# Fused normalised gated linear recurrence, S5 state-space branch and output projections

A Trainium2 kernel in Tile, and a series of changes to it. Each change is traced through the code, then its result is given.

The kernel takes 2048 tokens of width 1024 in four blocks of 512. The `phase_a_*` functions normalise a block with ScalarE squares and a VectorE scale, transpose it on TensorE and store it as a float32r high part `hhi` and remainder `hlo`. `Job` objects then stream weight columns through `dma_w` and `split_w`, accumulate matmuls in `psg` banks and hand each result to a `fin` function, while background generators prepare the next block. Recurrence units and `s5_run` produce intermediates that pass through DRAM tiles such as `ya_d` and `ys_d`, and a last loop over blocks applies the gates and projections. Tile's semaphores order accesses in traced order, the tags of each pool bound how many tiles are live, and deferred VectorE work waits in `rest_` until `settle()` traces it.

## The inputs

The reference program's inputs, by name, type and shape:

~~~text
x: float32 [1, 2048, 1024]
norm_g: float32 [1, 1024]
w_in: float32 [1, 1024, 7296]
mu_shift: float32 [1, 3200]
w0: float32 [1, 1024]
w_up: float32 [1, 64, 1024]
a0: float32 [1, 1024]
a_up: float32 [1, 64, 1024]
k_k: float32 [1, 1024]
k_a: float32 [1, 1024]
r_k: float32 [1, 16, 64]
lnx_g: float32 [1, 1024]
lnx_b: float32 [1, 1024]
lam_re: float32 [1, 32, 64]
lam_im: float32 [1, 32, 64]
log_dt: float32 [1, 32]
b_re: float32 [1, 32, 64, 16]
b_im: float32 [1, 32, 64, 16]
c_re: float32 [1, 32, 16, 64]
c_im: float32 [1, 32, 16, 64]
d_skip: float32 [1, 32, 16]
w_glu: float32 [1, 512, 1024]
b_glu: float32 [1, 1024]
p_a: float32 [1, 1024, 1024]
p_b: float32 [1, 512, 1024]
w_out: float32 [1, 1024, 1024]
final_g: float32 [1024]
~~~

## The kernel

This version passes the check below. Parts that the changes do not touch are left out, as marked.

~~~python
import math
from itertools import chain
from contextlib import ExitStack
import concourse.bass as bass
import concourse.tile as tile
from concourse import mybir
from concourse._compat import with_exitstack
from concourse.masks import make_identity
F32 = mybir.dt.float32
F32R = mybir.dt.float32r
AF = mybir.ActivationFunctionType
ALU = mybir.AluOpType
PSUM = bass.MemoryType.PSUM
DRAM = bass.MemoryType.DRAM
P = 128
T = 2048
D = 1024
NP = 8
TB = 512
NTB = T // TB
C = 64
NC = TB // C
G = 32
GB = 4
SC = 8
NCH = T // SC
EH = math.exp(-0.5)
MAGIC = 12582912.0
SKIP = ()
SOLVE = 6
GAP = 4
LAG = 4
KEEP = 1
SG0 = 4
SG1 = 24
NE0 = 2
ALT = 2
LAG2 = 5
YJ = 28
P1 = 13
P2 = 21
PRO = 1.3
OFF = 2
DOUBLE = (1, 9, 15, 21)
# ... lines 45 to 50 left out
class Woven:
    def __init__(self, eng):
        self.eng, self.chain, self.due = eng, iter(()), 0
    def step(self):
        if self.due and next(self.chain, 0) == 0:
            self.due = 0
        self.due = max(self.due - 1, 0)
    def catch_up(self, left=0):
        while self.due > left:
            self.step()
    def __getattr__(self, name):
        f = getattr(self.eng, name)
        def call(*a, **kw):
            r = f(*a, **kw)
            self.step()
            return r
        return call
# ... lines 68 to 99 left out
):
# ... lines 101 to 107 left out
    const = ctx.enter_context(tc.tile_pool(name="const", bufs=1))
    wp = ctx.enter_context(tc.tile_pool(name="wp", bufs=2))
    psg = ctx.enter_context(tc.tile_pool(name="psg", bufs=2, space=PSUM))
    psm = ctx.enter_context(tc.tile_pool(name="psm", bufs=3, space=PSUM))
    dram = ctx.enter_context(tc.tile_pool(name="dram", bufs=1, space=DRAM))
    def dtile(name, shape):
        return dram.tile(shape, F32, tag=name, name=name)
    ya_d = [dtile(f"ya_d{i}", [D, TB]) for i in range(NTB)]
    sa_d = [dtile(f"sa_d{i}", [D, TB]) for i in range(NTB)]
    sb_d = [dtile(f"sb_d{i}", [D, TB]) for i in range(NTB)]
# ... lines 118 to 122 left out
    def ctile(name, shape, dt=F32):
        return const.tile(shape, dt, tag=name, name=name)
# ... lines 125 to 127 left out
    ones = wp.tile([P, 4, P], F32, tag="raw", name="ones")[:, 0, :]
    pool.memset(ones, 0.0)
    for i in range(2):
        pool.memset(ones[64 * i:64 * i + 64, 64 * i:64 * i + 64], 1.0)
    dve.scalar_tensor_tensor(out=cen, in0=ones, scalar=-1.0 / 64, in1=ident, op0=ALU.mult, op1=ALU.add)
    amask = ctile("amask", [P, 2, C])
    pool.memset(amask, 1.0)
    for i in range(2):
        for j in range(2):
# ... lines 137 to 140 left out
            )
    smask = ctile("smask", [P, NC, C])
    pool.memset(smask, 1.0)
    pool.memset(smask[:, :, 0:1], 0.0)
# ... lines 145 to 151 left out
    def params():
        rows = wp.tile([P, 2, P], F32, tag="lraw", bufs=1, name="prows")
        prows, nrows = rows[0:93, 0, :], rows[0:8, 1, :]
        sp.dma_start(out=nrows, in_=norm_g[0].rearrange("(n p) -> n p", p=P))
        yield
        o = 0
        for src, n in ((mu_shift, 25), (w0, 8), (a0, 8), (k_k, 8), (k_a, 8), (r_k, 8), (lnx_g, 8), (lnx_b, 8), (d_skip, 4), (b_glu, 8)):
            s = src[0]
            if len(s.shape) == 2:
                s = s.rearrange("a b -> (a b)")
            sp.dma_start(out=prows[o:o + n, :], in_=s.rearrange("(n p) -> n p", p=P))
            o += n
        yield
        pps = psm.tile([P, 512], F32, tag="m", name="pps")
        pe.transpose(pps[:, 93:101], nrows, ident[0:8, 0:8])
        dve.tensor_copy(prm[:, 93:101], pps[:, 93:101])
        yield
        pps = psm.tile([P, 512], F32, tag="m", name="pps1")
        pe.transpose(pps[:, 0:93], prows, ident[0:93, 0:93])
        dve.tensor_copy(prm[:, 0:93], pps[:, 0:93])
        dve.tensor_scalar(out=pd[:, 0:25], in0=prm[:, 0:25], scalar1=-1.0, scalar2=1.0, op0=ALU.mult, op1=ALU.add)
        dve.tensor_scalar(out=pd[:, 25:41], in0=prm[:, 25:41], scalar1=0.5, scalar2=None, op0=ALU.mult)
        dve.tensor_scalar(out=pd[:, 41:49], in0=prm[:, 49:57], scalar1=0.5, scalar2=None, op0=ALU.mult)
        dve.tensor_scalar(out=pd[:, 49:57], in0=prm[:, 49:57], scalar1=-0.5, scalar2=1.0, op0=ALU.mult, op1=ALU.add)
        dve.tensor_scalar(out=pd2[:, 41:49], in0=prm[:, 41:49], scalar1=0.5, scalar2=None, op0=ALU.mult)
        dve.tensor_scalar(out=pd2[:, 49:57], in0=prm[:, 41:49], scalar1=-1.0, scalar2=None, op0=ALU.mult)
        dve.tensor_scalar(out=pd[:, 57:65], in0=prm[:, 85:93], scalar1=0.5, scalar2=None, op0=ALU.mult)
        yield
    def mu(i):
        return prm[:, i:i + 1]
    def omm(i):
        return pd[:, i:i + 1]
    def col(base, i, tl=None):
        tl = prm if tl is None else tl
        return tl[:, base + i:base + i + 1]
    def dma_w(src, nk, name, alt=False):
        raws = []
        for a in range(0, nk, 4):
            if a and alt:
                raw = hp.tile([P, 4, P], F32, tag="xa", name=f"raw_{name}_{a}")
            else:
                raw = wp.tile([P, 4, P], F32, tag="raw", name=f"raw_{name}_{a}")
            pool.dma_start(out=raw, in_=src[a * P:(a + 4) * P, :].rearrange("(k p) c -> p k c", p=P))
            raws.append(raw)
        return raws
    rest_ = []
    def split_later(hi, lo, src):
        act.copy(hi, src)
        rest_.append(lambda: dve.tensor_tensor(out=lo, in0=src, in1=hi.bitcast(F32), op=ALU.subtract))
    def split_w(raw, name, later=False):
        hi = wp.tile([P, 4, P], F32R, tag="whi", bufs=3, name=f"whi_{name}")
        lo = wp.tile([P, 4, P], F32R, tag="wlo", bufs=3, name=f"wlo_{name}")
        (split_later if later else split)(hi, lo, raw)
        return hi, lo
    def load_w(src, nk, name):
        return [split_w(raw, f"{name}_{i}") for i, raw in enumerate(dma_w(src, nk, name))]
    def gemm_g(ps, w, xs, nk, n=2):
        xhi, xlo = xs
        for k in range(nk):
# ... lines 211 to 214 left out
            if k % n == n - 1:
                yield 3 * n
    def gemm(ps, w, xs, nk):
        for _ in gemm_g(ps, w, xs, nk):
            pass
    def split(hi, lo, src, scale=None):
        if scale is None:
            act.copy(hi, src)
            dve.tensor_tensor(out=lo, in0=src, in1=hi.bitcast(F32), op=ALU.subtract)
        else:
            act.activation(out=hi, in_=src, func=AF.Copy, scale=scale)
            dve.scalar_tensor_tensor(out=lo, in0=src, scalar=scale, in1=hi.bitcast(F32), op0=ALU.mult, op1=ALU.subtract)
    phr = ctx.enter_context(ExitStack())
    hp = phr.enter_context(tc.tile_pool(name="hp", bufs=2, side="right"))
    phz = ctx.enter_context(ExitStack())
    zp = phz.enter_context(tc.tile_pool(name="zp", bufs=3, side="right"))
    gp = phz.enter_context(tc.tile_pool(name="gp", bufs=2, side="right"))
    ph1 = ExitStack()
    if True:
        one = ph1.enter_context(tc.tile_pool(name="one", bufs=1))
        phu = ExitStack()
        u1 = phu.enter_context(tc.tile_pool(name="u1", bufs=1, side="right"))
        sm = ph1.enter_context(tc.tile_pool(name="sm", bufs=3))
        pst = phu.enter_context(tc.tile_pool(name="pst", bufs=2, space=PSUM))
        pso = phu.enter_context(tc.tile_pool(name="pso", bufs=1, space=PSUM))
        drx = ph1.enter_context(tc.tile_pool(name="drx", bufs=2, space=DRAM))
        carry = one.tile([P, 25], F32, tag="carry", name="carry")
        pool.memset(carry, 0.0)
        phup = ExitStack()
        up = phup.enter_context(tc.tile_pool(name="up", bufs=2))
        ust = up.tile([P, NP, C], F32, tag="ust", bufs=1, name="ust")
        pool.memset(ust, 0.0)
        HS = (slice(0, 64), slice(64, 128))
        def drain(g):
            for _ in g:
                pass
        selr = one.tile([P, 32], F32, tag="selr", name="selr")
# ... lines 252 to 254 left out
        onec = one.tile([P, 2], F32, tag="onec", name="onec")
# ... lines 256 to 258 left out
        def c3(t):
            return t.rearrange("p (c t) -> p c t", t=C)
        H, XW, XA, Z, GT, U = {}, {}, {}, {}, {}, {}
        def scaled(ss, xs):
            for xq in xs:
                dve.tensor_scalar(out=xq, in0=xq, scalar1=ss[:, 0:1], scalar2=None, op0=ALU.mult)
        def rstd(ss):
            dve.tensor_tensor(out=ss[:, 0:1], in0=ss[:, 0:1], in1=ss[:, 1:2], op=ALU.add)
            dve.tensor_scalar(out=ss[:, 0:1], in0=ss[:, 0:1], scalar1=1.0 / D, scalar2=1e-6, op0=ALU.mult, op1=ALU.add)
            pool.tensor_tensor(out=ss[:, 0:1], in0=ss[:, 0:1], in1=mhalf, op=ALU.pow)
        def turn(tb, j, q, xq):
            hhi, hlo = H[tb]
            ps = psm.tile([P, 4, P], F32, tag="m", name=f"tps_{tb}_{j}_{q}")
            for i in range(4):
                pe.transpose(ps[:, i, :], xq[:, i * P:(i + 1) * P], ident)
            for i in range(4):
                k = 4 * q + i
                hi, lo = hhi[:, k, j * P:(j + 1) * P], hlo[:, k, j * P:(j + 1) * P]
                act.activation(out=hi, in_=ps[:, i, :], func=AF.Copy, scale=col(93, k))
                rest_.append(lambda hi=hi, lo=lo, src=ps[:, i, :], k=k: dve.scalar_tensor_tensor(out=lo, in0=src, scalar=col(93, k), in1=hi.bitcast(F32), op0=ALU.mult, op1=ALU.subtract))
        def new_h(tb):
            H[tb] = tuple(hp.tile([P, 8, TB], F32R, tag=t_, name=f"{t_}{tb}") for t_ in ("hhi", "hlo"))
        def phase_a_early(tb, first):
            new_h(tb)
            xs, sss = {}, {}
            def load(j):
                for q in range(2):
                    xs[j, q] = zp.tile([P, TB], F32, tag="rk"[q], name=f"x_{tb}_{j}_{q}")
                    sp.dma_start(out=xs[j, q], in_=x[tb * TB + j * P:tb * TB + (j + 1) * P, 512 * q:512 * q + 512])
            def front(j):
                ss = sss[j] = sm.tile([P, 2], F32, tag="ss", name=f"ss_{tb}_{j}")
                for q in range(2):
                    junk = zp.tile([P, TB], F32, tag="v", bufs=4, name=f"junk_{tb}_{j}_{q}")
                    act.activation(out=junk, in_=xs[j, q], func=AF.Square, accum_out=ss[:, q:q + 1])
                rstd(ss)
            NJ = TB // P
            load(0)
            par = params()
            next(par)
            load(1)
            load(2)
            next(par)
            first.dma()
            front(0)
            front(1)
            scaled(sss[0], (xs[0, 0], xs[0, 1]))
            next(par)
            for j in range(NJ):
                if j == 2:
                    first.split(1)
                    drain(par)
                if j + 1 < NJ:
                    scaled(sss[j + 1], (xs[j + 1, 0], xs[j + 1, 1]))
                if j + 2 < NJ:
                    front(j + 2)
                for q in range(2):
                    turn(tb, j, q, xs[j, q])
                    settle()
                if j + 3 < NJ:
                    load(j + 3)
                for q in range(2):
                    load_x(1, j, q)
        XL = {}
        def load_x(tb, j, q):
            if tb < NTB and j < TB // P:
                t0 = tb * TB + j * P
                if tb == 1 and j < 3:
                    pl, tag = u1, ("tha", "G", "kh", "eG", "y", "ysq")[2 * j + q]
                else:
                    pl, tag = gp, "xh"
                XL[tb, j, q] = pl.tile([P, TB], F32, tag=tag, name=f"x_{tb}_{j}_{q}")
                (sp if tb == 1 else pool).dma_start(out=XL[tb, j, q], in_=x[t0:t0 + P, 512 * q:512 * q + 512])
        SS = {}
        def square(tb, j, q):
            if tb == NTB:
                return None
            if q == 0:
                SS[tb, j] = sm.tile([P, 2], F32, tag="ss", name=f"ss_{tb}_{j}")
            ss = SS[tb, j]
            junk = psm.tile([P, 512], F32, tag="m", name=f"junk_{tb}_{j}_{q}")
            act.activation(out=junk, in_=XL[tb, j, q], func=AF.Square, accum_out=ss[:, q:q + 1])
            return ss
        def phase_a_second(tb):
            new_h(tb)
            def front(j):
                if j < TB // P:
                    for q in range(2):
                        ss = square(tb, j, q)
                    rstd(ss)
                    return ss
            ss = front(0)
            yield
            for j in range(TB // P):
                scaled(ss, (XL[tb, j, 0], XL[tb, j, 1]))
                yield
                yield
                turn(tb, j, 0, XL.pop((tb, j, 0)))
                yield
                turn(tb, j, 1, XL.pop((tb, j, 1)))
                ss = front(j + 1)
                yield
        def phase_a_late(tb):
            new_h(tb)
            if (tb, 0, 0) not in XL:
                for q in range(2):
                    load_x(tb, 0, q)
                yield
                yield
            if (tb, 0) not in SS:
                square(tb, 0, 0)
            for j in range(TB // P):
                nxt = (tb, j + 1) if j + 1 < TB // P else (tb + 1 if tb > 1 else NTB, 0)
                ss = square(tb, j, 1)
                rstd(ss)
                yield
                scaled(ss, (XL[tb, j, 0], XL[tb, j, 1]))
                yield
                for q in range(2):
                    turn(tb, j, q, XL.pop((tb, j, q)))
                    load_x(*nxt, q)
                    yield
                square(*nxt, 0)
                yield
        def shift(ps, dst, ci):
            act.activation(out=dst, in_=ps, func=AF.Copy, scale=omm(ci))
            def rest():
                dve.scalar_tensor_tensor(out=dst[:, 1:TB], in0=ps[:, 0:TB - 1], scalar=mu(ci), in1=dst[:, 1:TB], op0=ALU.mult, op1=ALU.add)
                dve.scalar_tensor_tensor(out=dst[:, 0:1], in0=carry[:, ci:ci + 1], scalar=mu(ci), in1=dst[:, 0:1], op0=ALU.mult, op1=ALU.add)
                act.copy(carry[:, ci:ci + 1], ps[:, TB - 1:TB])
            rest_.append(rest)
        late = []
        YA, YL = set(), set()
        DONE = dict(r=0, v=0)
        units = [(p, tb) for half in range(2) for p in range(NP) for tb in (2 * half, 2 * half + 1)]
        NU = len(units)
        def flush():
            for _ in range(len(late)):
                late.pop(0)()
        def settle():
            for _ in range(len(rest_)):
                rest_.pop(0)()
        class Job:
            def __init__(self, src, tbs, name, fin):
                self.src, self.tbs, self.name, self.fin = src, tbs, name, fin
                self.raws, self.w, self.bg, self.end, self.pre, self.need = None, [], None, None, None, None
                self.alt = self.early = False
            def dma(self):
                if self.raws is None:
                    self.raws = dma_w(self.src, 8, self.name, self.alt)
                    if self.pre and self.early:
                        self.pre()
                        self.pre = None
            def split(self, i):
                self.dma()
                while len(self.w) <= i:
                    self.w.append(split_w(self.raws[len(self.w)], f"{self.name}_{len(self.w)}", True))
            def run(self):
                pss = [psg.tile([P, TB], F32, tag="g", name=f"p{self.name}_{tb}") for tb in self.tbs]
# ... lines 417 to 441 left out
        LEFT = [0]
        def stream(js):
# ... lines 444 to 477 left out
            settle()
        def with_bg(js, g, gap, end=True):
            def spaced():
                for _ in g:
                    for _ in range(gap):
                        yield
            b = spaced()
            for j in js:
                j.bg = b
            if end:
                js[-1].end = b
            return js
        def lora(tbs):
            def fin(tb, ps):
                zl = gp.tile([P, TB], F32, tag="sq", name=f"zl{tb}")
                shift(ps, zl, 24)
                XW[tb] = hp.tile([P, TB], F32R, tag="xw", name=f"xw{tb}")
                XA[tb] = hp.tile([P, TB], F32R, tag="xa", name=f"xa{tb}")
                def more():
                    act.activation(out=zl[0:64], in_=zl[0:64], func=AF.Tanh)
                    act.copy(XA[tb][64:128], zl[64:128])
                    act.copy(XW[tb][0:64], zl[0:64])
                    def last():
                        dve.tensor_tensor(out=XA[tb][0:64], in0=zl[64:128], in1=XA[tb][64:128].bitcast(F32), op=ALU.subtract)
                        dve.tensor_tensor(out=XW[tb][64:128], in0=zl[0:64], in1=XW[tb][0:64].bitcast(F32), op=ALU.subtract)
                    rest_.append(last)
                late.append(more)
# ... lines 505 to 507 left out
        def rkv(p, tbs):
            jobs = []
            for i, key in enumerate(("r", "k", "v")):
                def fin(tb, ps, i=i, key=key):
                    dst = zp.tile([P, TB], F32, tag=key, bufs=4 if key == "v" else 3, name=f"z{key}{tb}_{p}")
                    shift(ps, dst, i * 8 + p)
                    rest_.append(lambda: Z.__setitem__((p, tb, key), dst))
# ... lines 515 to 520 left out
        def extra(kind, i, tbs):
            c0 = base[kind] + i * P
            def fin(tb, ps):
                nm = f"{kind}{i}_{tb}"
                t = gp.tile([P, TB], F32, tag="sq", name="ex" + nm)
                if kind == "gb" or kind == "ga":
                    act.activation(out=t, in_=ps, func=AF.Tanh, scale=0.5)
                    def rest():
                        GA.add((kind, i, tb))
                        dve.scalar_tensor_tensor(out=t, in0=t, scalar=1.0, in1=ps, op0=ALU.add, op1=ALU.mult)
                        pool.dma_start(out=(gb_d if kind == "gb" else ga_d)[tb][i * P:(i + 1) * P, :], in_=t)
                    rest_.append(rest)
                elif kind == "u":
                    tv, pv_ = t.rearrange("p (s c) -> p s c", s=SC), ps.rearrange("p (c s) -> p s c", s=SC)
                    for s in range(SC):
                        act.copy(tv[:, SC - 1 - s, :], pv_[:, s, :])
                    pool.dma_start(out=us_d[i][:, :, tb * 64:(tb + 1) * 64], in_=t.rearrange("p (s c) -> p s c", s=SC))
                else:
                    act.activation(out=t, in_=ps, func=AF.Tanh, scale=0.5)
                    dst = sa_d if kind == "ma" else sb_d
                    pool.dma_start(out=dst[tb][i * P:(i + 1) * P, :], in_=t)
            return Job(w_in[:, c0:c0 + P], tbs, f"{kind}{i}{tbs[0]}", fin)
        def load_ya(tb):
            hhi = hp.tile([P, 8, TB], F32R, tag="hhi", name=f"yhi{tb}")
            hlo = hp.tile([P, 8, TB], F32R, tag="hlo", name=f"ylo{tb}")
            H[NTB + tb] = (hhi, hlo)
            raws = []
            for k in range(9):
                while k < 8 and (k, tb) not in YA:
                    yield
                if k < 8:
                    raws.append(gp.tile([P, TB], F32, tag="xh", name=f"yraw{tb}_{k}"))
                    pool.dma_start(out=raws[k], in_=ya_d[tb][k * P:(k + 1) * P, :])
                    yield
                if k == 8:
                    yield
                    yield
                    yield
                if k:
                    split_later(hhi[:, k - 1, :], hlo[:, k - 1, :], raws[k - 1])
                    yield
            YL.add(tb)
        def stage_a(m, tbs):
            sgs = {}
            def pre():
                for tb in tbs:
                    pl, tag = (hp, "xw") if m % 2 and SG0 <= 8 * tb + m < SG1 else (gp, "sq")
                    sgs[tb] = pl.tile([P, TB], F32, tag=tag, name=f"sg{m}_{tb}")
                    sp.dma_start(out=sgs[tb], in_=sa_d[tb][m * P:(m + 1) * P, :])
            def fin(key, ps):
                tb = key - NTB
                dve.scalar_tensor_tensor(out=sgs[tb], in0=sgs[tb], scalar=1.0, in1=ps, op0=ALU.add, op1=ALU.mult)
                sp.dma_start(out=pa_d[tb][m * P:(m + 1) * P, :], in_=sgs[tb])
            j = Job(p_a[:, m * P:(m + 1) * P], tuple(NTB + tb for tb in tbs), f"pa{m}_{tbs[0]}", fin)
            j.pre, j.alt, j.early = pre, 8 * tbs[0] + m >= ALT, SG0 <= 8 * tbs[0] + m < SG1
            j.need = lambda: DONE["r"] == NU and all(tb in YL for tb in tbs)
            return j
        LW = {}
        GA = set()
        lora_lo = one.tile([P, 2, P], F32R, tag="llo", name="lora_lo")
        for j in range(2):
            pool.memset(lora_lo[HS[1 - j], j, :].bitcast(F32), 0.0)
        def lora_dma(p):
            lraw = wp.tile([P, 2, P], F32, tag="lraw", bufs=1, name=f"lraw_{p}_{len(LW)}")
            for i, src in enumerate((w_up, a_up)):
                for j in range(2):
                    sp.dma_start(out=lraw[64 * j:64 * j + 64, i, :], in_=src[0, :, p * P:(p + 1) * P])
            return lraw
        def lora_w(p, half, lraw):
            n = f"_{p}_{half}"
            lhi = wp.tile([P, 2, P], F32R, tag="lhi", bufs=1, name="lhi" + n)
            llo = lora_lo
            act.copy(lhi, lraw)
            for j in range(2):
                dve.tensor_tensor(out=llo[HS[j], j, :], in0=lraw[HS[j], j, :], in1=lhi[HS[j], j, :].bitcast(F32), op=ALU.subtract)
            LW[p, half] = (lhi, llo)
        def prep1(p, tb):
# ... lines 598 to 602 left out
            psi = psm.tile([P, TB], F32, tag="m", name="psi" + n)
            pe.matmul(psi, lhi[:, 1, :], xa, start=True, stop=False)
            pe.matmul(psi, llo[:, 1, :], xa, start=False, stop=True)
            th = u1.tile([P, TB], F32, tag="tha", name="tha" + n)
            act.activation(out=th, in_=psi, func=AF.Tanh, bias=col(33, p, pd), scale=0.5)
            psw = psm.tile([P, TB], F32, tag="m", name="psw" + n)
            pe.matmul(psw, lhi[:, 0, :], xw, start=True, stop=False)
            pe.matmul(psw, llo[:, 0, :], xw, start=False, stop=True)
            g = u1.tile([P, TB], F32, tag="G", name="G" + n)
# ... lines 612 to 614 left out
            sq = gp.tile([P, TB], F32, tag="sq", name="sq" + n)
            kh = u1.tile([P, TB], F32, tag="kh", name="kh" + n)
# ... lines 617 to 622 left out
            eg = u1.tile([P, TB], F32, tag="eG", name="eG" + n)
# ... lines 624 to 627 left out
            pss = psm.tile([P, TB], F32, tag="m", name="pss" + n)
# ... lines 629 to 631 left out
            dd = sm.tile([P, NC], F32, tag="dd", name="dd" + n)
# ... lines 633 to 639 left out
            bk = u1.tile([P, NC, 3, C], F32, tag="BK", name="BK" + n)
# ... lines 641 to 646 left out
            dec = sm.tile([P, NC, 1], F32, tag="dec", name="dec" + n)
            dve.tensor_copy(dec, c3(eg)[:, :, C - 1:C])
            ar = up.tile([P, NC, 2 * C], F32, tag="AR", bufs=3, name="AR" + n)
# ... lines 650 to 656 left out
        def post1(p, tb):
            n = f"_{p}_{tb}"
            u = U[p, tb]
            po = u["po"]
            y = u1.tile([P, TB], F32, tag="y", name="y" + n)
            act.copy(y, po)
            u["y"] = y
        def post1b(p, tb):
            n = f"_{p}_{tb}"
            u = U[p, tb]
            sq = u1.tile([P, TB], F32, tag="ysq", name="ysq" + n)
            act.activation(out=sq, in_=u["y"], func=AF.Square)
            u["ysq"] = sq
            gt = GT[p, tb] = gp.tile([P, TB], F32, tag="gt", bufs=1, name="gt" + n)
            sp.dma_start(out=gt, in_=ga_d[tb][p * P:(p + 1) * P, :])
        def bcast2(dst, src):
            for h in range(2):
                sp.dma_start(out=dst[HS[h]], in_=src[h].partition_broadcast(64))
        def sums(a, b, i):
            ps = psm.tile([P, TB], F32, tag="m", name=f"sums{i}")
# ... lines 677 to 680 left out
            rows = u1.tile([P, TB], F32, tag="ysq", name=f"rows{i}")
            yield
            sd = drx.tile([4, TB], F32, tag="sd", name=f"sd{i}")
            sd2 = drx.tile([2, TB], F32, tag="sd2", name=f"sd2{i}")
# ... lines 685 to 690 left out
            if b:
                cmp_ = sm.tile([P, 8], F32, tag="cmp", name=f"cmp{i}")
                sp.dma_start(out=cmp_, in_=sd[0:2].rearrange("r (a b) -> (r a) b", b=8))
            if a:
                rkb = U[a]["rkb"] = u1.tile([P, TB], F32, tag="rkv", bufs=3, name=f"rkb{i}")
                bcast2(rkb, sd[2:4])
            yield
            if b:
# ... lines 699 to 701 left out
                rs = U[b]["rs"] = u1.tile([P, TB], F32, tag="ysq", name=f"rs{i}")
# ... lines 703 to 723 left out
        def prep2(p, tb):
# ... lines 725 to 727 left out
            at = up.tile([P, NC, 2, 2, C], F32, tag="AT", name="AT" + n)
            ld = drx.tile([2, 2, NC, 32, 32], F32, tag="ld", name="ld" + n)
            for c2 in range(NC // 4):
                pas = [psm.tile([P, 4, 2 * C], F32, tag="m", name=f"A{n}_{c2}_{h}") for h in range(2)]
# ... lines 732 to 750 left out
            ix = u1.tile([P, 32, 32], F32, tag="IX", name="IX" + n)
# ... lines 752 to 754 left out
            bt = up.tile([P, NC, 2, C], F32, tag="BT", name="BT" + n)
            for c2 in range(NC // 4):
                pb = psm.tile([P, 4, P], F32, tag="m", name=f"pb{n}_{c2}")
# ... lines 758 to 764 left out
            su = up.tile([P, NC, P], F32, tag="SU", name="SU" + n)
            u.update(su=su, at=at, bt=bt)
            pv = psm.tile([P, NC // 2, P], F32, tag="m", name="pv" + n)
# ... lines 768 to 776 left out
            rf = u1.tile([P, 8, 32], F32, tag="RF", name="RF" + n)
            tm = u1.tile([P, 8, 32], F32, tag="TM", name="TM" + n)
# ... lines 779 to 798 left out
            rd = drx.tile([2, 2, NC, 8, 4, 32], F32, tag="rd", name="rd" + n)
# ... lines 800 to 802 left out
            r64 = up.tile([P, NC, C], F32, tag="R64", name="R64" + n)
# ... lines 804 to 811 left out
            t11 = u1.tile([P, NC, 32], F32, tag="TM", name="T11" + n)
            zt = u1.tile([P, NC, 32], F32, tag="RF", name="ZT" + n)
# ... lines 814 to 816 left out
            pz = psm.tile([P, TB], F32, tag="m", name="pz" + n)
# ... lines 818 to 827 left out
            pr = psm.tile([P, TB], F32, tag="m", name="pr" + n)
# ... lines 829 to 836 left out
        def scan(p, tb):
# ... lines 838 to 840 left out
            po = u["po"] = pso.tile([P, TB], F32, tag="o", name="po" + n)
            for c in range(NC):
                dec = decs[:, c, :]
                cur = su[:, c, :]
                px = pst.tile([P, 512], F32, tag="st", name=f"px{n}_{c}")
                pe.matmul(px[:, 0:P], at[:, c, 0].rearrange("p h t -> p (h t)"), cur, start=True, stop=True)
                rh = sm.tile([P, P], F32, tag="rh", bufs=1, name=f"rh{n}_{c}")
                dve.tensor_copy(rh, px[:, 0:P])
                us = sm.tile([P, C], F32, tag="us", name=f"us{n}_{c}")
# ... lines 850 to 855 left out
                pu = pst.tile([P, 512], F32, tag="st", name=f"pu{n}_{c}")
# ... lines 857 to 861 left out
                pn = pst.tile([P, 512], F32, tag="st", name=f"pn{n}_{c}")
# ... lines 863 to 875 left out
        MU, AD, SU = ALU.mult, ALU.add, ALU.subtract
        S5 = {}
        def tt(o_, a, b, op):
            dve.tensor_tensor(out=o_, in0=a, in1=b, op=op)
        def ts(o_, a, s1, op0, s2=None, op1=None):
            if op1 is None:
                dve.tensor_scalar(out=o_, in0=a, scalar1=s1, scalar2=None, op0=op0)
            else:
                dve.tensor_scalar(out=o_, in0=a, scalar1=s1, scalar2=s2, op0=op0, op1=op1)
        def s5_setup():
            pages = {}
            def st(name, shape=None, tag=None):
# ... lines 888 to 891 left out
                if pg is None or pg[1] + n > TB:
                    pg = pages[key] = [zp.tile([P, TB], F32, tag=key, bufs=4 if key == "v" else 3, name="s5_" + name), 0]
# ... lines 894 to 898 left out
            lam = u1.tile([G, 2, 2, C], F32, tag="kh", name="lamrows")
# ... lines 900 to 919 left out
            for i, t_ in enumerate((lr, li)):
                ps = psm.tile([P, 512], F32, tag="m", name=f"lamps{i}")
# ... lines 922 to 927 left out
            x1 = u1.tile([P, G, 16], F32, tag="tha", name="x1")
            x2 = u1.tile([P, G, 16], F32, tag="G", name="x2")
            tb3 = u1.tile([P, G, 16], F32, tag="eG", name="tb3")
# ... lines 931 to 1000 left out
            HG = G // 2
# ... lines 1002 to 1060 left out
            for i, cr in enumerate(crs):
                for a in range(4):
                    ps = psm.tile([P, 512], F32, tag="m", name=f"cps{i}_{a}")
# ... lines 1064 to 1076 left out
            def bc(f):
                return f.unsqueeze(2).to_broadcast([P, G, 16])
# ... lines 1079 to 1090 left out
        def s5_run(gm):
            ph2 = ExitStack()
            s1 = ph2.enter_context(tc.tile_pool(name="s5c", bufs=1))
            sa = ph2.enter_context(tc.tile_pool(name="s5a", bufs=2))
# ... lines 1095 to 1097 left out
            NB = G // GB
            sel = s1.tile([P, SC, P], F32, tag="sel", name="sel")
            CE, CW, TB_ = {}, {}, {}
            pps_ = [s1.tile([P, NCH + 1], F32, tag=f"pp{i}", name=f"pp{i}") for i in range(2)]
            for t_ in pps_:
                dve.memset(t_[:, 0:1], 0.0)
            def tables_e(B):
                cw = s1.tile([P, 2, GB, NCH + 1], F32, tag="cw", name=f"cw{B}")
# ... lines 1106 to 1110 left out
                while m < NCH:
# ... lines 1112 to 1115 left out
                    tmp = s1.tile([P, 2, GB, NCH // 2], F32, tag="cwt", name=f"cwt{B}_{m}")
# ... lines 1117 to 1136 left out
            def spread(b):
                ce = CE[b] = sb.tile([P, 2, GB, NCH + 1], F32, tag="ce", name=f"ce{b}")
                for j in range(2):
                    sp.dma_start(out=ce[HS[j]], in_=CW[b // 2][HS[b % 2]])
            TM_ = {}
            def tables_m(b):
# ... lines 1143 to 1145 left out
                def pw(t_, lo_):
                    return t_[:, lo_:lo_ + SC, gs].rearrange("p s g -> p g s").unsqueeze(2).to_broadcast(shp)
                def cf(t_):
                    return t_[:, gs, :].unsqueeze(3).to_broadcast(shp)
                def comb(dst, lo_, c_a, c_b):
                    tmp = s1.tile(shp, F32, tag="tmp", name=f"tmp{n}_{lo_}")
                    tt(dst, pw(plr, lo_), cf(c_a), MU)
                    yield
                    tt(tmp, pw(pli, lo_), cf(c_b), MU)
                    yield
                    tt(dst, dst, tmp, AD)
                    yield
                ur_ = sa.tile([P, GB, NCH], F32, tag="uR", name="uR" + n)
                r0 = 64 * (b % 2)
                sp.dma_start(out=ur_, in_=us_d[b // 2][r0:r0 + 64].rearrange("(g h) s c -> (h s) g c", h=16))
                i1 = s1.tile(shp, F32, tag="i1", name="i1" + n)
# ... lines 1162 to 1164 left out
                kps = psm.tile([P, GB, 16], F32, tag="m", name="kps" + n)
                for g in range(GB):
                    pe.matmul(kps[:, g, :], i1[:, g].rearrange("p h s -> p (h s)"), cst1[:, GB * b + g, :], start=True, stop=True)
                ps = (psk or psm).tile([P, GB, P], F32, tag="m", name="mps" + n)
# ... lines 1169 to 1171 left out
                m1 = sa.tile([P, GB, P], F32, tag="m1", name="m1" + n)
                m2 = sa.tile([P, GB, P], F32, tag="m2", name="m2" + n)
# ... lines 1174 to 1176 left out
                ks = s1.tile([P, GB, 16], F32, tag="ks", name="ks" + n)
# ... lines 1178 to 1180 left out
                o1 = sb.tile(shp, F32, tag="o1", name="o1" + n)
                o2 = sb.tile(shp, F32, tag="o2", name="o2" + n)
                yield from comb(o1, 1, cst1, cst2)
                tps = (psk or psm).tile([P, SC, GB, 16], F32, tag="m", name="tps" + n)
# ... lines 1185 to 1190 left out
                tk = sb.tile(shp, F32, tag="tk", name="tk" + n)
# ... lines 1192 to 1195 left out
            def head(j):
                b, g = divmod(j, GB)
                m1, m2, ur_ = TM_[b]
                px = PX[j] = psm.tile([P, 2, NCH], F32, tag="m", name=f"px{j}")
                pe.matmul(px[:, 0, :], m1[:, g, :], ur_[:, g, :], start=True, stop=True)
                pe.matmul(px[:, 1, :], m2[:, g, :], ur_[:, g, :], start=True, stop=True)
            def middle(j):
# ... lines 1203 to 1205 left out
                xx = sb.tile([P, 2, NCH], F32, tag="xx", name=f"xx{j}")
# ... lines 1207 to 1215 left out
                yy = sb.tile([P, 2, NCH], F32, tag="yy", name=f"yy{j}")
# ... lines 1217 to 1219 left out
            def tail(j):
                b, g = divmod(j, GB)
                o1, o2, tk, ur_ = TB_[b]
                if j % 2 == 0:
                    PY[j // 2] = psy.tile([P, 2, NCH], F32, tag="y", name=f"py{j}")
# ... lines 1225 to 1229 left out
            def gelu(j):
                b, g = divmod(2 * j, GB)
                yo = hp.tile([P, 2, NCH], F32, tag="xw", name=f"yo{j}")
                act.activation(out=yo, in_=PY.pop(j), func=AF.Gelu_apprx_tanh)
                r0 = 64 * (b % 2) + 16 * g
                if b >= NB - 2:
                    for i in range(2):
                        sp.dma_start(out=YR3[0][r0 + 16 * i:r0 + 16 * i + 16, :], in_=yo[:, i, 0:TB // SC])
                sp.dma_start(out=ys_d[b // 2][r0:r0 + 32].rearrange("(g h) s c -> (h s) g c", h=16), in_=yo)
            def until(g_, done, b):
                while b not in done:
                    next(g_)
# ... lines 1242 to 1258 left out
            sb = phz.enter_context(tc.tile_pool(name="s5b", bufs=2, side="right"))
            psy = ph2.enter_context(tc.tile_pool(name="psy", bufs=2, space=PSUM))
            psk = ph2.enter_context(tc.tile_pool(name="psk", bufs=1, space=PSUM))
# ... lines 1262 to 1272 left out
            YR3.append(gp.tile([P, TB], F32, tag="gt", bufs=1, name="ysraw0_3"))
            for j in range(G + 3):
# ... lines 1275 to 1281 left out
                for step in range(5):
                    next(mid, None)
                    if step == 0 and j + 1 < G:
                        until(tm, TM_, (j + 1) // GB)
                        head(j + 1)
                    if step == 2 and 1 <= j <= G:
                        until(tm, TB_, (j - 1) // GB)
                        tail(j - 1)
                    if step == 3:
                        if g == 0 and b + 1 < NB and b:
                            drain(tm)
                            tm = tables_m(b + 1)
                        if g == 0 and b % 2 == 0 and b + 2 < NB:
                            te = tables_e(b // 2 + 1)
                    next(tm, None)
                    next(te, None)
                    settle()
                    if j >= YJ and step in (0, 4):
                        next(ys0, None)
                    if step == 4 and 1 <= j <= G and (j - 1) % 2:
                        gelu((j - 1) // 2)
                    credit += rate
                    while credit >= 1 and LEFT[0] > KEEP:
                        credit -= 1
                        next(gm, None)
            while LEFT[0] > KEEP:
                next(gm)
            drain(ys0)
            ph2.close()
        units = [(p, tb) for half in range(2) for p in range(NP) for tb in (2 * half, 2 * half + 1)]
        NU = len(units)
# ... lines 1313 to 1322 left out
        it = iter(exs)
        def take(n, tbs):
            return [extra(*next(it), tbs) for _ in range(n)]
        pro = with_bg(lora((0,)) + rkv(0, (0,)), phase_a_second(1), 1) + lora((1,)) + rkv(0, (1,))
        pro2 = take(1, h0) + rkv(1, h0)
        for q, ne in zip(range(2, 8), (4, 4, 5, 4, 4, 4)):
            jobs += take(ne, h0) + rkv(q, h0)
        xs = list(it)
        jobs += [extra(*e, (0,)) for e in xs]
        jobs += with_bg([extra(*e, (1,)) for e in xs], phase_a_late(2), 1)
        it = iter(exs)
        e0 = [next(it) for _ in range(NE0)]
        jobs += with_bg(lora((2,)) + rkv(0, (2,)) + [extra(*e, (2,)) for e in e0], phase_a_late(3), 1) + lora((3,)) + rkv(0, (3,)) + [extra(*e, (3,)) for e in e0]
        for q, ne in zip(range(1, 8), (3 - NE0, 4, 4, 4, 4, 4, 4)):
            jobs += take(ne, h1) + rkv(q, h1)
        xs = list(it)
        ns = 3
        jobs += [extra(*e, h1) for e in xs[:-ns]]
        jobs += [extra(*e, (2,)) for e in xs[-ns:]]
        jobs += with_bg([extra(*e, (3,)) for e in xs[-ns:]], load_ya(0), 1, False)
        jobs += with_bg([stage_a(m, (0,)) for m in range(8)], load_ya(1), 1, False)
        late_jobs = [stage_a(m, (1,)) for m in range(8)]
        jobs += with_bg(late_jobs, load_ya(2), 1, False)
        jobs += with_bg([stage_a(m, (2,)) for m in range(8)], load_ya(3), 1, False)
        jobs += [stage_a(m, (3,)) for m in range(8)]
        ph3 = ctx.enter_context(ExitStack())
        YS, YR3 = {}, []
        def load_ys(tb, ks):
            if tb not in YS:
                if tb:
                    YS[tb] = [e0.tile([P, 4, TB], F32R, tag="ys" + t_, name=f"ys{t_}{tb}") for t_ in ("hi", "lo")]
                else:
                    YS[tb] = [hp.tile([P, 8, TB], F32R, tag="h" + t_, name=f"ys{t_}{tb}") for t_ in ("hi", "lo")]
            hi, lo = YS[tb]
            for k in ks:
                if k == 3 and tb == 0:
                    raw = YR3[0]
                elif tb:
                    raw = e0.tile([P, TB], F32, tag="ysr", bufs=2, name=f"ysraw{tb}_{k}")
                else:
                    raw = gp.tile([P, TB], F32, tag="xh", name=f"ysraw{tb}_{k}")
                if k < 3 or tb:
                    sp.dma_start(out=raw.rearrange("p (s c) -> p s c", s=SC), in_=ys_d[k][:, :, tb * 64:(tb + 1) * 64])
                yield
                split(hi[:, k, :].rearrange("p (c s) -> p c s", s=SC), lo[:, k, :].rearrange("p (c s) -> p c s", s=SC), raw.rearrange("p (s c) -> p c s", s=SC))
                yield
        def load_4(src, name, i):
            pl, tag = ((e3, "raw"), (wp, "raw"), (hp, "xa"))[i]
            raw = pl.tile([P, 4, P], F32, tag=tag, bufs=2, name=f"raw_{name}")
            pool.dma_start(out=raw, in_=src.rearrange("(k p) c -> p k c", p=P))
            return raw
        WG = {}
        def load_glu(h, m, tb):
            if (h, m, tb) not in WG:
                c0 = 512 * (h - 1) + m * P
                WG[h, m, tb] = load_4(w_glu[:, c0:c0 + P], f"glu{h}{m}_{tb}", h % 2 if tb or m > 1 else 1 + (m + h) % 2)
            return WG[h, m, tb]
        with tc.manual_schedule():
# ... lines 1381 to 1460 left out
            e3 = ph3.enter_context(tc.tile_pool(name="e3", bufs=2))
            e0 = ph3.enter_context(tc.tile_pool(name="e0", bufs=1))
# ... lines 1463 to 1471 left out
    if True:
        e2 = ph3.enter_context(tc.tile_pool(name="e2", bufs=2))
        e1 = ph3.enter_context(tc.tile_pool(name="e1", bufs=1))
        pso = ph3.enter_context(tc.tile_pool(name="psout", bufs=1, space=PSUM))
        for tb in range(NTB):
# ... lines 1477 to 1479 left out
            gb = e1.tile([P, 4, TB], F32, tag="gbl", name=f"gbl{tb}")
            sp.dma_start(out=gb, in_=gb_d[tb].rearrange("(k p) t -> p k t", p=P))
            bhi = e1.tile([P, 4, TB], F32R, tag="ybhi", name=f"ybhi{tb}")
            blo = e1.tile([P, 4, TB], F32R, tag="yblo", name=f"yblo{tb}")
            for m in range(4):
                w = [split_w(load_glu(2, m, tb), f"glu2{m}_{tb}")]
                ps = psg.tile([P, TB], F32, tag="g", name=f"pg2{m}_{tb}")
                gemm(ps, w, (hi, lo), 4)
                th = e2.tile([P, TB], F32, tag="gth", name=f"g2th{m}_{tb}")
# ... lines 1489 to 1491 left out
                ps = psg.tile([P, TB], F32, tag="g", name=f"pg1{m}_{tb}")
# ... lines 1493 to 1495 left out
            if tb == 0:
                phr.close()
                wo = ph3.enter_context(tc.tile_pool(name="wo", bufs=1))
                fgb = wo.tile([P, D], F32, tag="fgb", name="fgb")
                sp.dma_start(out=fgb, in_=final_g.partition_broadcast(P))
                whi = wo.tile([P, 8, D], F32R, tag="wohi", name="wohi")
                wlo = wo.tile([P, 8, D], F32R, tag="wolo", name="wolo")
                for k in range(8):
                    raw = e2.tile([P, 8, P], F32, tag="xres", name=f"woraw{k}")
# ... lines 1505 to 1507 left out
            mhi = e1.tile([P, 8, TB], F32R, tag="mhi", name=f"mhi{tb}")
            mlo = e1.tile([P, 8, TB], F32R, tag="mlo", name=f"mlo{tb}")
            for m in range(8):
                w = [split_w(load_4(p_b[:, m * P:(m + 1) * P], f"pb{m}_{tb}", m % 2), f"pb{m}_{tb}")]
                ps = psg.tile([P, TB], F32, tag="g", name=f"ppb{m}_{tb}")
                gemm(ps, w, (bhi, blo), 4)
                sg = e2.tile([P, TB], F32, tag="sgb", name=f"sgb{m}_{tb}")
                sp.dma_start(out=sg, in_=sb_d[tb][m * P:(m + 1) * P, :])
                pa = e2.tile([P, TB], F32, tag="pal", name=f"pal{m}_{tb}")
# ... lines 1517 to 1520 left out
            for j in range(TB // P):
                t0 = tb * TB + j * P
                js = slice(j * P, (j + 1) * P)
                xt = e2.tile([P, D], F32, tag="xres", name=f"xres{tb}_{j}")
                sp.dma_start(out=xt, in_=x[t0:t0 + P, :])
                sq = e2.tile([P, D], F32, tag="osq", bufs=1, name=f"osq{tb}_{j}")
                ss = e2.tile([P, 2], F32, tag="oss", name=f"oss{tb}_{j}")
                for q in range(2):
                    ps = pso.tile([P, TB], F32, tag=f"out{q}", name=f"pout{tb}_{j}_{q}")
# ... lines 1530 to 1543 left out
_INS = ['x', 'norm_g', 'w_in', 'mu_shift', 'w0', 'w_up', 'a0', 'a_up', 'k_k', 'k_a', 'r_k', 'lnx_g', 'lnx_b',
        'lam_re', 'lam_im', 'log_dt', 'b_re', 'b_im', 'c_re', 'c_im', 'd_skip', 'w_glu', 'b_glu', 'p_a', 'p_b',
        'w_out', 'final_g']
_OUTS = [((1, 2048, 1024), 'float32')]
def kernel(**inputs):
# ... lines 1549 to 1555 left out
    for name in _INS:
        a = _np.ascontiguousarray(inputs[name])
        arrays[f"in_{name}_dram"] = a
        args.append(nc.dram_tensor(f"in_{name}_dram", a.shape, _mybir.dt.from_np(a.dtype), kind="ExternalInput").ap())
    for i, (shape, dtype) in enumerate(_OUTS):
        dt = _mybir.dt.from_np(_np.dtype(dtype))
        args.append(nc.dram_tensor(f"out_{i}_dram", shape, dt, kind="ExternalOutput").ap())
# ... lines 1563 to 1568 left out
~~~

## The check

Each version is built for the chip and then run in the instruction-level simulator with its race detector on. The run must end, and the outputs must be finite and agree with the reference within bounds. A version can fail by a data race (a PSUM bank conflict among them), a semaphore race, a deadlock, NaN or inf, wrong values, a read of memory that it has not written, or a refusal by the build. The simulator fills memory that was never written with NaN and refuses most reads of bytes that still belong to an earlier tile. Tile gives a tile its slot at its first write; tiles of one tag take their slots in the order in which the code first writes them, while other ready work may be reordered; a deadlock over slots is found when the kernel is built.

## Change 1, to the kernel above

~~~diff
--- before.py
+++ after.py
@@ -564,7 +564,7 @@
             sgs = {}
             def pre():
                 for tb in tbs:
-                    pl, tag = (hp, "xw") if m % 2 and SG0 <= 8 * tb + m < SG1 else (gp, "sq")
+                    pl, tag = gp, "sq"
                     sgs[tb] = pl.tile([P, TB], F32, tag=tag, name=f"sg{m}_{tb}")
                     sp.dma_start(out=sgs[tb], in_=sa_d[tb][m * P:(m + 1) * P, :])
             def fin(key, ps):
@@ -572,7 +572,7 @@
                 dve.scalar_tensor_tensor(out=sgs[tb], in0=sgs[tb], scalar=1.0, in1=ps, op0=ALU.add, op1=ALU.mult)
                 sp.dma_start(out=pa_d[tb][m * P:(m + 1) * P, :], in_=sgs[tb])
             j = Job(p_a[:, m * P:(m + 1) * P], tuple(NTB + tb for tb in tbs), f"pa{m}_{tbs[0]}", fin)
-            j.pre, j.alt, j.early = pre, 8 * tbs[0] + m >= ALT, SG0 <= 8 * tbs[0] + m < SG1
+            j.pre, j.alt, j.early = pre, (m, tbs) not in ((0, (0,)), (1, (0,))), False
             j.need = lambda: DONE["r"] == NU and all(tb in YL for tb in tbs)
             return j
         LW = {}
~~~

Every `sgs` tile in `stage_a` now comes from `gp` tag `sq`, `early` is always false, and the condition for `alt` is rewritten. Two things are to be checked: whether the two `sq` slots are released by earlier code before each `pre` writes one, and whether `pre` still runs before `fin` reads `sgs[tb]` for every job without the early call in `dma`.

Every `stage_a` job here has one block in `tbs`, so its `pre` writes one `sq` tile. Its `fin` multiplies that tile in place and stores it to `pa_d`, the tile's last access. With two slots, from the third job of such a run on, a job's `sgs` tile waits only for the tile of two jobs earlier. In the kernel above the `xw` range covers `8 * tb + m` from 4 to 23, so jobs 24 to 31 already write eight `sq` tiles in a row, odd `m` included, through the same `Job` code. Jobs 0 to 3 do likewise. The other 20 jobs now join that rotation, one tile each, and `load_ya` behind them uses only `xh`, `hhi` and `hlo`. The ten tiles that leave `xw` only lighten that tag.

`dma` calls `pre` and clears it only under `self.early`; otherwise `self.pre` stays set. Jobs 0 to 3 and 24 to 31 had `early` false already, and their `fin` indexes `sgs`, a dict that only `pre` fills, so the ordinary call precedes `fin`. All 32 jobs now take that call.

The new `alt` is false for `m` 0 and 1 of block 0 only, exactly where `8 * tbs[0] + m >= ALT` is false, so use of `xa` is unchanged.

Verdict: it passes the check.

Result: the version passed the check.

## Change 2, to the kernel above

~~~diff
--- before.py
+++ after.py
@@ -288,7 +288,7 @@
             def front(j):
                 ss = sss[j] = sm.tile([P, 2], F32, tag="ss", name=f"ss_{tb}_{j}")
                 for q in range(2):
-                    junk = zp.tile([P, TB], F32, tag="v", bufs=4, name=f"junk_{tb}_{j}_{q}")
+                    junk = psm.tile([P, 512], F32, tag="m", name=f"junk_{tb}_{j}_{q}")
                     act.activation(out=junk, in_=xs[j, q], func=AF.Square, accum_out=ss[:, q:q + 1])
                 rstd(ss)
             NJ = TB // P
~~~

The discarded `Square` output `junk` in `phase_a_early` moves from `zp` tag `v` to `psm` tag `m` in PSUM. Two things are to be checked: whether the three `m` slots rotate among `junk`, `pps` and `tps` tiles with each released by earlier code, and whether `junk` is a legal one-bank fp32 write that leaves the `accum_out` sums in `ss` unchanged.

`phase_a_early` now writes 18 tiles of tag `m`: eight `junk`, two `pps` and eight `tps`. A `junk` tile has one access, the activation that writes it. Each `pps` tile gets its `pe.transpose` and its `dve.tensor_copy` in the same segment of `params`. Each `tps` tile gets four transposes and four activations in `turn`, and its four `rest_` closures are traced by the `settle()` directly after that `turn`. Whenever an `m` tile is first written, all accesses of every earlier `m` tile are therefore already traced. Waits over the three slots point only backwards and cannot close a circle.

The tile is `[P, 512]` fp32, 2048 bytes per partition, one bank. The PSUM page of the Trainium skill lets ScalarE write 4-byte types there, and `square` already issues this same form into tag `m`. The source is still `xs[j, q]` and the sum still goes to `ss[:, q:q + 1]`. By the skill's page on ScalarE activation tables, ACTIVATE takes SBUF or PSUM operands and the accumulator adds the fp32 results along the free dimension, so the sums are unchanged. Nothing reads `junk`.

Tag `v` only loses tiles, and `rkv` still asks for its four buffers.

Verdict: it passes the check.

Result: the version passed the check.

## Change 3, on top of change 2

~~~diff
--- before.py
+++ after.py
@@ -125,7 +125,7 @@
     ident = ctile("ident", [P, P])
     make_identity(nc, ident)
     cen = ctile("cen", [P, P])
-    ones = wp.tile([P, 4, P], F32, tag="raw", name="ones")[:, 0, :]
+    ones = wp.tile([P, 4, P], F32, tag="wlo", bufs=3, name="ones")[:, 0, :]
     pool.memset(ones, 0.0)
     for i in range(2):
         pool.memset(ones[64 * i:64 * i + 64, 64 * i:64 * i + 64], 1.0)
@@ -259,14 +259,18 @@
         def c3(t):
             return t.rearrange("p (c t) -> p c t", t=C)
         H, XW, XA, Z, GT, U = {}, {}, {}, {}, {}, {}
-        def scaled(ss, xs):
-            for xq in xs:
-                dve.tensor_scalar(out=xq, in0=xq, scalar1=ss[:, 0:1], scalar2=None, op0=ALU.mult)
+        GB_ = []
+        def scaled(ss, xs, whole=False):
+            for q, xq in enumerate(xs):
+                if whole:
+                    dve.scalar_tensor_tensor(out=xq, in0=xq, scalar=ss[:, 0:1], in1=GB_[0][:, 512 * q:512 * q + 512], op0=ALU.mult, op1=ALU.mult)
+                else:
+                    dve.tensor_scalar(out=xq, in0=xq, scalar1=ss[:, 0:1], scalar2=None, op0=ALU.mult)
         def rstd(ss):
             dve.tensor_tensor(out=ss[:, 0:1], in0=ss[:, 0:1], in1=ss[:, 1:2], op=ALU.add)
             dve.tensor_scalar(out=ss[:, 0:1], in0=ss[:, 0:1], scalar1=1.0 / D, scalar2=1e-6, op0=ALU.mult, op1=ALU.add)
             pool.tensor_tensor(out=ss[:, 0:1], in0=ss[:, 0:1], in1=mhalf, op=ALU.pow)
-        def turn(tb, j, q, xq):
+        def turn(tb, j, q, xq, whole=False):
             hhi, hlo = H[tb]
             ps = psm.tile([P, 4, P], F32, tag="m", name=f"tps_{tb}_{j}_{q}")
             for i in range(4):
@@ -283,7 +287,7 @@
             xs, sss = {}, {}
             def load(j):
                 for q in range(2):
-                    xs[j, q] = zp.tile([P, TB], F32, tag="rk"[q], name=f"x_{tb}_{j}_{q}")
+                    xs[j, q] = zp.tile([P, TB], F32, tag="rk"[q], name=f"x_{tb}_{j}_{q}") if j < 3 else zp.tile([P, TB], F32, tag="v", bufs=4, name=f"x_{tb}_{j}_{q}")
                     sp.dma_start(out=xs[j, q], in_=x[tb * TB + j * P:tb * TB + (j + 1) * P, 512 * q:512 * q + 512])
             def front(j):
                 ss = sss[j] = sm.tile([P, 2], F32, tag="ss", name=f"ss_{tb}_{j}")
@@ -293,29 +297,32 @@
                 rstd(ss)
             NJ = TB // P
             load(0)
+            gb_ = u1.tile([P, NC, 3, C], F32, tag="BK", name="gbc").rearrange("p a b c -> p (a b c)")[:, 0:D]
+            GB_.append(gb_)
+            sp.dma_start(out=gb_, in_=norm_g[0].partition_broadcast(P))
+            for j in range(1, NJ):
+                load(j)
             par = params()
             next(par)
-            load(1)
-            load(2)
             next(par)
+            front(0)
             first.dma()
-            front(0)
+            scaled(sss[0], (xs[0, 0], xs[0, 1]), True)
             front(1)
-            scaled(sss[0], (xs[0, 0], xs[0, 1]))
-            next(par)
             for j in range(NJ):
+                if j == 1:
+                    next(par)
                 if j == 2:
+                    drain(par)
+                if j == 3:
                     first.split(1)
-                    drain(par)
+                for q in range(2):
+                    turn(tb, j, q, xs[j, q], True)
                 if j + 1 < NJ:
-                    scaled(sss[j + 1], (xs[j + 1, 0], xs[j + 1, 1]))
+                    scaled(sss[j + 1], (xs[j + 1, 0], xs[j + 1, 1]), True)
+                settle()
                 if j + 2 < NJ:
                     front(j + 2)
-                for q in range(2):
-                    turn(tb, j, q, xs[j, q])
-                    settle()
-                if j + 3 < NJ:
-                    load(j + 3)
                 for q in range(2):
                     load_x(1, j, q)
         XL = {}
@@ -349,12 +356,12 @@
             ss = front(0)
             yield
             for j in range(TB // P):
-                scaled(ss, (XL[tb, j, 0], XL[tb, j, 1]))
-                yield
-                yield
-                turn(tb, j, 0, XL.pop((tb, j, 0)))
-                yield
-                turn(tb, j, 1, XL.pop((tb, j, 1)))
+                scaled(ss, (XL[tb, j, 0], XL[tb, j, 1]), True)
+                yield
+                yield
+                turn(tb, j, 0, XL.pop((tb, j, 0)), True)
+                yield
+                turn(tb, j, 1, XL.pop((tb, j, 1)), True)
                 ss = front(j + 1)
                 yield
         def phase_a_late(tb):
~~~

A broadcast `norm_g` tile is multiplied in by `scaled` for the first two token blocks, `turn` gains a `whole` parameter, and early loads, parameter steps and `ones` are rearranged. Two things are to be checked: whether `norm_g` enters `hhi` and `hlo` exactly once across `scaled` and `turn`, and whether `prm[:, 93:101]` is written before any `turn` reads `col(93, k)`.

`scaled` with `whole` true multiplies by `ss[:, 0:1]` and by `GB_[0]`, the broadcast `norm_g`. `turn` takes `whole` in its signature, but no line of its body tests it. It still runs `act.activation(out=hi, in_=ps[:, i, :], func=AF.Copy, scale=col(93, k))` and a closure with the same `col(93, k)`. For blocks 0 and 1 `norm_g` therefore enters twice. That is a fault of values, visible only when the outputs are compared.

`col(93, k)` is a column of `prm[:, 93:101]`. Its writer is `dve.tensor_copy(prm[:, 93:101], pps[:, 93:101])`, in the third segment of `params`. Two `next(par)` calls stand before the loop; they issue the DMAs of `nrows` and of `prows`. The third call now stands under `if j == 1`.

At `j == 0` both `turn` calls are traced first. Their eight activations read columns 93 to 100 of `prm`, and the closures at `settle()` read them again. Tile orders accesses as traced, so the later copy becomes a write after those reads and no read waits for it. The first activation of `turn(tb, 0, 0, ...)` reads unwritten `prm`, long before the doubled factor reaches an output.

Verdict: it reads memory that it has not written, or goes out of bounds.

Result: the version read memory that it had not written, or went out of bounds.

~~~text
RuntimeError: Attempt to read data for sbuf tensor prm_125 (id: 13) accessed memory that's uninitialized
~~~

## Change 4, on top of change 2

This one passes the check and is taken as given; later changes start from it.

~~~diff
--- before.py
+++ after.py
@@ -125,7 +125,7 @@
     ident = ctile("ident", [P, P])
     make_identity(nc, ident)
     cen = ctile("cen", [P, P])
-    ones = wp.tile([P, 4, P], F32, tag="raw", name="ones")[:, 0, :]
+    ones = wp.tile([P, 4, P], F32, tag="wlo", bufs=3, name="ones")[:, 0, :]
     pool.memset(ones, 0.0)
     for i in range(2):
         pool.memset(ones[64 * i:64 * i + 64, 64 * i:64 * i + 64], 1.0)
@@ -259,18 +259,27 @@
         def c3(t):
             return t.rearrange("p (c t) -> p c t", t=C)
         H, XW, XA, Z, GT, U = {}, {}, {}, {}, {}, {}
-        def scaled(ss, xs):
-            for xq in xs:
-                dve.tensor_scalar(out=xq, in0=xq, scalar1=ss[:, 0:1], scalar2=None, op0=ALU.mult)
+        GB_ = []
+        def scaled(ss, xs, whole=False):
+            for q, xq in enumerate(xs):
+                if whole:
+                    dve.scalar_tensor_tensor(out=xq, in0=xq, scalar=ss[:, 0:1], in1=GB_[0][:, 512 * q:512 * q + 512], op0=ALU.mult, op1=ALU.mult)
+                else:
+                    dve.tensor_scalar(out=xq, in0=xq, scalar1=ss[:, 0:1], scalar2=None, op0=ALU.mult)
         def rstd(ss):
             dve.tensor_tensor(out=ss[:, 0:1], in0=ss[:, 0:1], in1=ss[:, 1:2], op=ALU.add)
             dve.tensor_scalar(out=ss[:, 0:1], in0=ss[:, 0:1], scalar1=1.0 / D, scalar2=1e-6, op0=ALU.mult, op1=ALU.add)
             pool.tensor_tensor(out=ss[:, 0:1], in0=ss[:, 0:1], in1=mhalf, op=ALU.pow)
-        def turn(tb, j, q, xq):
+        def turn(tb, j, q, xq, whole=False):
             hhi, hlo = H[tb]
             ps = psm.tile([P, 4, P], F32, tag="m", name=f"tps_{tb}_{j}_{q}")
             for i in range(4):
                 pe.transpose(ps[:, i, :], xq[:, i * P:(i + 1) * P], ident)
+            if whole:
+                hi, lo = hhi[:, 4 * q:4 * q + 4, j * P:(j + 1) * P], hlo[:, 4 * q:4 * q + 4, j * P:(j + 1) * P]
+                act.copy(hi, ps)
+                rest_.append(lambda: dve.tensor_tensor(out=lo, in0=ps, in1=hi.bitcast(F32), op=ALU.subtract))
+                return
             for i in range(4):
                 k = 4 * q + i
                 hi, lo = hhi[:, k, j * P:(j + 1) * P], hlo[:, k, j * P:(j + 1) * P]
@@ -283,7 +292,7 @@
             xs, sss = {}, {}
             def load(j):
                 for q in range(2):
-                    xs[j, q] = zp.tile([P, TB], F32, tag="rk"[q], name=f"x_{tb}_{j}_{q}")
+                    xs[j, q] = zp.tile([P, TB], F32, tag="rk"[q], name=f"x_{tb}_{j}_{q}") if j < 3 else zp.tile([P, TB], F32, tag="v", bufs=4, name=f"x_{tb}_{j}_{q}")
                     sp.dma_start(out=xs[j, q], in_=x[tb * TB + j * P:tb * TB + (j + 1) * P, 512 * q:512 * q + 512])
             def front(j):
                 ss = sss[j] = sm.tile([P, 2], F32, tag="ss", name=f"ss_{tb}_{j}")
@@ -293,29 +302,32 @@
                 rstd(ss)
             NJ = TB // P
             load(0)
+            gb_ = u1.tile([P, NC, 3, C], F32, tag="BK", name="gbc").rearrange("p a b c -> p (a b c)")[:, 0:D]
+            GB_.append(gb_)
+            sp.dma_start(out=gb_, in_=norm_g[0].partition_broadcast(P))
+            for j in range(1, NJ):
+                load(j)
             par = params()
             next(par)
-            load(1)
-            load(2)
             next(par)
+            front(0)
             first.dma()
-            front(0)
+            scaled(sss[0], (xs[0, 0], xs[0, 1]), True)
             front(1)
-            scaled(sss[0], (xs[0, 0], xs[0, 1]))
-            next(par)
             for j in range(NJ):
+                if j == 1:
+                    next(par)
                 if j == 2:
+                    drain(par)
+                if j == 3:
                     first.split(1)
-                    drain(par)
+                for q in range(2):
+                    turn(tb, j, q, xs[j, q], True)
                 if j + 1 < NJ:
-                    scaled(sss[j + 1], (xs[j + 1, 0], xs[j + 1, 1]))
+                    scaled(sss[j + 1], (xs[j + 1, 0], xs[j + 1, 1]), True)
+                settle()
                 if j + 2 < NJ:
                     front(j + 2)
-                for q in range(2):
-                    turn(tb, j, q, xs[j, q])
-                    settle()
-                if j + 3 < NJ:
-                    load(j + 3)
                 for q in range(2):
                     load_x(1, j, q)
         XL = {}
@@ -349,12 +361,12 @@
             ss = front(0)
             yield
             for j in range(TB // P):
-                scaled(ss, (XL[tb, j, 0], XL[tb, j, 1]))
-                yield
-                yield
-                turn(tb, j, 0, XL.pop((tb, j, 0)))
-                yield
-                turn(tb, j, 1, XL.pop((tb, j, 1)))
+                scaled(ss, (XL[tb, j, 0], XL[tb, j, 1]), True)
+                yield
+                yield
+                turn(tb, j, 0, XL.pop((tb, j, 0)), True)
+                yield
+                turn(tb, j, 1, XL.pop((tb, j, 1)), True)
                 ss = front(j + 1)
                 yield
         def phase_a_late(tb):
~~~

## Change 5, on top of change 4

~~~diff
--- before.py
+++ after.py
@@ -361,12 +361,12 @@
             ss = front(0)
             yield
             for j in range(TB // P):
-                scaled(ss, (XL[tb, j, 0], XL[tb, j, 1]), True)
-                yield
-                yield
-                turn(tb, j, 0, XL.pop((tb, j, 0)), True)
-                yield
-                turn(tb, j, 1, XL.pop((tb, j, 1)), True)
+                scaled(ss, (XL[tb, j, 0], XL[tb, j, 1]))
+                yield
+                yield
+                turn(tb, j, 0, XL.pop((tb, j, 0)))
+                yield
+                turn(tb, j, 1, XL.pop((tb, j, 1)))
                 ss = front(j + 1)
                 yield
         def phase_a_late(tb):
~~~

`phase_a_second` returns to the default forms of `scaled` and `turn`, while `phase_a_early` keeps the `whole` forms. Two things are to be checked: whether block 1 receives `norm_g` exactly once, through `col(93, k)` from a `prm[:, 93:101]` already written, and whether the four `rest_` closures of each `turn` are traced before code that needs their `tps` slot in tag `m`.

With `whole` false, `scaled` multiplies block 1 by `ss[:, 0:1]` alone, and `turn` passes its `if whole:` branch and applies `col(93, k)`: once for `hi`, and once to the same source for `lo` before `hi` is subtracted. Block 1 thus gets one factor `norm_g`; block 0 gets its one factor from `GB_[0]`. `prm[:, 93:101]` is written by the third `next(par)`, at `j == 1` of `phase_a_early`. That is a plain function, and the only generator that its own lines advance is `par`. `phase_a_second(1)` runs behind `lora((0,)) + rkv(0, (0,))`, whose matmuls read the `H[0]` that `phase_a_early` fills, so the write is traced first.

Each `turn` now appends four closures where one stood, between unchanged yields. `settle()` empties `rest_` whatever its length, so the call that freed a `tps` slot still frees it. Two unsettled `tps` tiles leave a third `m` slot, and the two `junk` tiles of `front(j + 1)` pass through it, since nothing reads them. `phase_a_early` ends with no closure pending, as `settle()` follows `first.split(1)` at `j == 3`.

`gbc` is now read only in `phase_a_early`, before any unit reaches `bk` in tag `BK`.

Verdict: it passes the check.

Result: the version passed the check.
